# A change to a kernel

A Trainium2 kernel in Tile for eight cores. Each change is traced through the code before it is run; then its result is given, and at the end why.

## The inputs

From the reference program:

~~~python
D_MODEL = 1024
BATCH = 1
SEQ = 512
DEPTH = 1
N_MEM = 256
HG_HEADS = 4
HG_DK = 128
HG_DV = 128
ML_HEADS = 4
ML_DK = 128
ML_DV = 128
D_HG = HG_HEADS * HG_DV
D_ML = ML_HEADS * ML_DV
D_MIX = D_HG + D_ML
CHUNK = 64
ML_CONV = 4
FFN_CONV = 3
D_FF = 2816
CA_HEADS = 4
CA_DH = D_MODEL // CA_HEADS
ALPHA = (2.0 * DEPTH) ** 0.25
BETA = (8.0 * DEPTH) ** -0.25
LN_EPS = 1e-5
NEG_BIG = -1e30
IN_SIZES = (HG_HEADS * HG_DK, HG_HEADS * HG_DK, D_HG, D_HG,
            ML_HEADS * ML_DK, ML_HEADS * ML_DK, D_ML, D_ML, ML_HEADS, ML_HEADS)
IN_SPLITS = tuple(int(c) for c in np.cumsum(IN_SIZES)[:-1])
D_IN = int(sum(IN_SIZES))
FG_START = int(sum(IN_SIZES[:-1]))
kernel_name = 'hybrid_hgrn2_mlstm_deepnorm'
_first_inputs = setup_float32
_narrow_inputs = setup_float32
~~~

The reference program's inputs, by name, type and shape, before any split over the cores:

~~~text
x: bfloat16 [1, 512, 1024]
mem: bfloat16 [1, 256, 1024]
w_in: bfloat16 [1, 1024, 4104]
b_in: bfloat16 [1, 4104]
hg_lb_logits: bfloat16 [2, 512]
hg_norm_w: bfloat16 [1, 512]
ml_conv_w: bfloat16 [1, 4, 1024]
ml_conv_b: bfloat16 [1, 1024]
ml_norm_w: bfloat16 [1, 512]
w_out: bfloat16 [1, 1024, 1024]
ln1_g: bfloat16 [1, 1024]
ln1_b: bfloat16 [1, 1024]
ca_wq: bfloat16 [1, 1024, 1024]
ca_wkv: bfloat16 [1, 1024, 2048]
ca_wo: bfloat16 [1, 1024, 1024]
ln2_g: bfloat16 [1, 1024]
ln2_b: bfloat16 [1, 1024]
ffn_w_up: bfloat16 [1, 1024, 5632]
ffn_conv_w: bfloat16 [1, 3, 5632]
ffn_conv_b: bfloat16 [1, 5632]
ffn_w_down: bfloat16 [1, 2816, 1024]
ln3_g: bfloat16 [1, 1024]
ln3_b: bfloat16 [1, 1024]
~~~

## The kernel

This version passes the check below. Parts that the changes do not touch are left out, as marked.

~~~python
import concourse.bass as bass
import concourse.tile as tile
from concourse import mybir
from concourse.kernels.custom_comms import mesh
BF = mybir.dt.bfloat16
F32 = mybir.dt.float32
U16 = mybir.dt.uint16
AL = mybir.AluOpType
AF = mybir.ActivationFunctionType
AX = mybir.AxisListType
ALPHA = 2.0 ** 0.25
EPS = 1e-5
GRP = [list(range(8))]
def input_shard_spec():
    return {}
# ... lines 16 to 21 stand in the diff
    ) as pt, tc.psum_pool(name="pw", bufs=1) as pw:
        x = sb.tile([128, 4, 1024], BF, name="x")
# ... lines 24 to 48 stand in the diff
                in_=ins["w_in"][0, :, bass.ds(ty * 2048 + h * 128 + WOFF[j], 128)].rearrange("(k p) c -> p k c", p=128),
# ... lines 50 to 65 stand in the diff
        vb = sb.tile([128, 128], BF, name="vb")
        S.dma_start(out=vb[:], in_=ins["b_in"][0:1, bass.ds(ty * 2048 + 1024 + h * 128, 128)].broadcast_to([128, 128]))
        load_win(2)
        load_win(3)
        mem = sb.tile([128, 2, 1024], BF, name="mem")
        S.dma_start(out=mem[:], in_=ins["mem"][0].rearrange("(a p) d -> p a d", p=128))
        wk = sb.tile([128, 8, 128], BF, name="wk")
        wv = sb.tile([128, 8, 128], BF, name="wv")
        S.dma_start(out=wk[:], in_=ins["ca_wkv"][0, :, bass.ds(pid * 128, 128)].rearrange("(k p) c -> p k c", p=128))
        S.dma_start(out=wv[:], in_=ins["ca_wkv"][0, :, bass.ds(1024 + pid * 128, 128)].rearrange("(k p) c -> p k c", p=128))
        wout = sb.tile([128, 8, 1024], BF, name="wout")
        wq = sb.tile([128, 8, 1024], BF, name="wq")
# ... lines 78 to 111 stand in the diff
        P.memset(on128[:], 1.0 / 128)
        on1024 = sb.tile([128, 128], BF, name="on1024")
# ... lines 114 to 127 stand in the diff
            for k in range(8):
# ... lines 129 to 143 stand in the diff
                T.matmul(p[:], lhsT=win[j][:, k, 0:128], rhs=xT[:, k, :], start=k == 0, stop=k == 7)
            return p
        def proj_v(j, n):
            pp = []
            for ap in range(2):
                p = ps.tile([128, 2, n], F32, name="mm")
                for aa in range(2):
                    a = ap * 2 + aa
                    for k in range(8):
                        T.matmul(p[:, aa, :], lhsT=xT[:, k, a * 128 : (a + 1) * 128], rhs=win[j][:, k, 0:n], start=k == 0, stop=k == 7)
# ... lines 154 to 369 stand in the diff
                    T.matmul(pB[:, i:4], lhsT=onesq[:], rhs=lf[:, 0 : 4 - i], start=False, stop=i == 3, skip_group_check=True)
                Bs = sa.tile([128, 4], F32, name="Bs")
# ... lines 372 to 433 stand in the diff
                        j = jp * 2 + jj
# ... lines 435 to 461 stand in the diff
            mesh.tile_mesh_alltoall_device(tc, ya[:], y[:].rearrange("p (s r) -> p s r", s=8), replica_groups=GRP)
            kva = sl_.tile([128, 8, 512], BF, name="kva")
            mesh.tile_mesh_allgather_device(tc, kva[:], kvs[:], "R p f -> S p R f", replica_groups=GRP)
            def mm_rows(src, w):
                p = [ps.tile([128, 4, 64], F32, name="mm") for _ in range(2)]
                for kh in range(2):
                    for j in range(8):
                        for k in range(kh * 4, kh * 4 + 4):
                            T.matmul(p[j // 4][:, j % 4, :], lhsT=w[:, k, j * 128 : (j + 1) * 128], rhs=src[:, k, :],
                                     start=k == 0 and j % 4 == 0, stop=k == 7, skip_group_check=True)
                return p
            def layer_norm(p, res, gi, name, mid=None):
                z = sl_.tile([128, 8, 64], BF, name=name + "z")
                z2 = sl_.tile([128, 8, 64], BF, name=name + "z2")
                st = ps.tile([128, 2, 64], F32, name="mm")
                for hf in range(2):
                    sl = slice(hf * 4, hf * 4 + 4)
                    V.scalar_tensor_tensor(z[:, sl], res[:, sl], ALPHA, p[hf][:], op0=AL.mult, op1=AL.add)
                    A.activation(z2[:, sl], z[:, sl], AF.Square)
                    for k in range(hf * 4, hf * 4 + 4):
                        T.matmul(st[:, 0, :], lhsT=on1024[:], rhs=z[:, k, :], start=k == 0, stop=k == 7, skip_group_check=True)
                for k in range(8):
                    T.matmul(st[:, 1, :], lhsT=on1024[:], rhs=z2[:, k, :], start=k == 0, stop=k == 7, skip_group_check=True)
                msq = sl_.tile([128, 64], F32, name=name + "msq")
                A.activation(msq[:], st[:, 0, :], AF.Square)
# ... lines 487 to 489 left out
                V.tensor_tensor(var[:], st[:, 1, :], msq[:], op=AL.subtract)
# ... lines 491 to 503 left out
                for hf in range(2):
                    sl = slice(hf * 4, hf * 4 + 4)
                    V.tensor_tensor(t3[:, sl], t2[:, sl], rstd[:].unsqueeze(1).broadcast_to([128, 4, 64]), op=AL.mult)
                for hf in range(2):
                    sl = slice(hf * 4, hf * 4 + 4)
# ... lines 509 to 517 left out
            psc = [ps.tile([128, 256], F32, name="mm") for _ in range(2)]
# ... lines 519 to 521 left out
            ptp = [pt.tile([128, 2, 128], BF, name="tp") for _ in range(2)]
            pT = sl_.tile([128, 2, 2, 128], BF, name="pT")
            poa = [ps.tile([128, 4, 64], F32, name="mm") for _ in range(2)]
# ... lines 525 to 541 left out
            for hp in range(2):
                for hh in range(2):
                    hd = hp * 2 + hh
                    for j in range(2):
                        for mt in range(2):
                            T.matmul(poa[hp][:, hh * 2 + j, :], lhsT=kva[:, hd * 2 + j, 256 + mt * 128 : 384 + mt * 128],
                                     rhs=pT[:, hp, mt, hh * 64 : hh * 64 + 64], start=mt == 0, stop=mt == 1, skip_group_check=True)
                (V.tensor_copy if hp else A.copy)(oa[:, hp * 4 : hp * 4 + 4], poa[hp][:])
            x2 = layer_norm(mm_rows(oa, wo), x1, 2, "l2", mid=lambda: warm(6))
            A.preload_act_table_set("gelu_apprx_tanh_and_others")
            xg = [sl_.tile([128, 8, 256], BF, name=f"xg{i}") for i in range(2)]
            for kh in range(2):
                mesh.tile_mesh_allgather_device(tc, xg[kh][:], x2[:, kh * 4 : kh * 4 + 4].rearrange("p k r -> p (k r)"),
                                                "R p f -> S p R f", replica_groups=GRP)
            warm(10, rhs=x2[:].rearrange("p k r -> p (k r)"))
            hf_ = [sl_.tile([128, 512], BF, name=f"hffn{i}") for i in range(3)]
            groups = [(i, part) for i in range(3) for part in range(2)]
            pus, accs, gts = [], [], [None] * 3
            def up(g, kh):
                i, part = groups[g]
                w = FW[i]
                if kh == 0:
                    pus.append(ps.tile([128, 512], F32, name="mm"))
                v = xg[kh][:].rearrange("p s (k r) -> p k s r", k=4)
                for k in range(4):
                    kk = kh * 4 + k
                    T.matmul(pus[g][0:w, :], lhsT=wup[:, part, kk, i * 128 : i * 128 + w], rhs=v[:, k], start=kk == 0, stop=kk == 7,
                             skip_group_check=True)
# ... lines 570 to 576 stand in the diff
                V.scalar_tensor_tensor(acc[0:w, 2:512], pu[0:w, 0:510], pbc[0:w, r : r + 1], acc[0:w, 2:512], op0=AL.mult, op1=AL.add)
                accs.append(acc)
            def gelu(i):
                gts[i] = sl_.tile([128, 512], F32, name="gt", bufs=2)
                w = FW[i]
                A.activation(gts[i][0:w, :], accs[2 * i][0:w, :], AF.Gelu_apprx_tanh)
            def hmul(i):
                w = FW[i]
                V.tensor_tensor(hf_[i][0:w, :], gts[i][0:w, :], accs[2 * i + 1][0:w, :], op=AL.mult)
            for g in range(4):
                up(g, 0)
# ... lines 588 to 597 left out
            A.preload_act_table_set("natural_log_exp_and_others")
            pds = []
            def down(ct, i):
                w = FW[i]
                if i == 0:
                    pds.append(ps.tile([128, 512], F32, name="mm"))
                T.matmul(pds[ct][:], lhsT=wdn[0:w, i, ct * 128 : (ct + 1) * 128], rhs=hf_[i][0:w, :], start=i == 0, stop=i == 2,
                         skip_group_check=True)
# ... lines 606 to 620 left out
            pz = [ps.tile([128, 4, 64], F32, name="mm") for _ in range(2)]
# ... lines 622 to 627 left out
                pfin = pt.tile([64, 4, 128], BF, name="tp")
# ... lines 629 to 634 left out
~~~

## The check

Each version is built for the chip and then run in the instruction-level simulator with its race detector on. The run must end, and the outputs must be finite and agree with the reference within bounds. A version can fail by a data race, a semaphore race, a deadlock, NaN or inf, wrong values, a read of memory that it has not written, or a refusal by the build. The simulator fills memory that was never written with NaN and refuses most reads of bytes that still belong to an earlier tile. Tile gives a tile its slot at its first write; tiles of one tag take their slots in the order in which the code first writes them, while other ready work may be reordered; a deadlock over slots is found when the kernel is built.

## Change 1, to the kernel above

~~~diff
--- before.py
+++ after.py
@@ -16,6 +16,7 @@
 def kernel(tc, ins, outs):
     nc = tc.nc
     V, A, P, T, S = nc.vector, nc.scalar, nc.gpsimd, nc.tensor, nc.sync
+    PE_, ACT_, DVE_ = mybir.EngineType.PE, mybir.EngineType.Activation, mybir.EngineType.DVE
     out = outs[0]
     with tc.sbuf_pool(name="sb", bufs=1) as sb, tc.psum_pool(name="ps", bufs=5) as ps, tc.psum_pool(
         name="pt", bufs=2
@@ -24,25 +25,21 @@
         xv = ins["x"][0].rearrange("(a p) d -> p a d", p=128)
         for a in range(4):
             S.dma_start(out=x[:, a, :], in_=xv[:, a, :])
-        A.preload_act_table_set("natural_log_exp_and_others")
         ones = sb.tile([128, 512], BF, name="ones")
         P.memset(ones[:], 1.0)
         ident = sb.tile([128, 128], BF, name="ident")
         P.affine_select(ident[:], ones[:, 0:128], pattern=[[1, 128]], compare_op=AL.is_equal, fill=0.0, base=0, channel_multiplier=-1)
-        pa = sb.tile([32, 128], BF, name="pa")
-        V.memset(pa[:], 0.0)
-        pb = sb.tile([48, 128], BF, name="pb")
-        pbw = sb.tile([4, 2, 352], BF, name="pbw")
         scratch = pw.tile([128, 512], F32, name="scratch")
         def warm(n, rhs=None):
             for _ in range(n):
                 T.matmul(scratch[:], lhsT=ones[:, 0:128], rhs=ones[:] if rhs is None else rhs, start=True, stop=True, skip_group_check=True)
+        warm(6)
         pid = nc.partition_id()
         h = pid % 4
         ty = pid // 4
         WN = [133, 128, 128, 128]
         win = [sb.tile([128, 8, WN[j]], BF, name=f"win{j}") for j in range(4)]
-        WOFF = [512 + ty * 512, 0, 1024 - ty * 512, 1536]
+        WOFF = [512 + ty * 512, 1024 - ty * 1024, ty * 512, 1536]
         def load_win(j):
             S.dma_start(
                 out=win[j][:, :, 0:128],
@@ -50,16 +47,15 @@
             )
         load_win(0)
         A.dma_start(out=win[0][:, :, 128:133], in_=ins["w_in"][0, :, bass.ds(4096 + h, 5)].rearrange("(k p) c -> p k c", p=128))
-        P.dma_start(
+        pa = sb.tile([16, 128], BF, name="pa")
+        A.dma_start(
             out=pa[0:4, :],
             in_=ins["b_in"][0, bass.ds(ty * 2048, 2048)].rearrange("(a b) -> a b", a=4)[:, bass.ds(h * 128, 128)],
         )
-        P.dma_start(out=pa[4:6, :], in_=ins["hg_lb_logits"][:, bass.ds(h * 128, 128)])
-        P.dma_start(out=pa[6:7, :], in_=ins["hg_norm_w"][:, bass.ds(h * 128, 128)])
-        P.dma_start(out=pa[7:8, :], in_=ins["ml_norm_w"][:, bass.ds(h * 128, 128)])
-        for m in range(2):
-            P.dma_start(out=pa[8 + 4 * m : 12 + 4 * m, :], in_=ins["ml_conv_w"][0, :, bass.ds(512 * m + h * 128, 128)])
-        P.dma_start(out=pa[16:18, :], in_=ins["ml_conv_b"][0].rearrange("(m b) -> m b", m=2)[:, bass.ds(h * 128, 128)])
+        A.dma_start(out=pa[4:12, :], in_=ins["ml_conv_w"][0].rearrange("j (m b) -> (j m) b", b=512)[:, bass.ds(h * 128, 128)])
+        A.dma_start(out=pa[12:14, :], in_=ins["ml_conv_b"][0].rearrange("(m b) -> m b", m=2)[:, bass.ds(h * 128, 128)])
+        A.dma_start(out=pa[14:16, :], in_=ins["hg_lb_logits"][:, bass.ds(h * 128, 128)])
+        A.preload_act_table_set("natural_log_exp_and_others")
         load_win(1)
         gb = sb.tile([128, 5], BF, name="gb")
         S.dma_start(out=gb[:], in_=ins["b_in"][0:1, bass.ds(4096 + h, 5)].broadcast_to([128, 5]))
@@ -78,34 +74,49 @@
         wo = sb.tile([128, 8, 1024], BF, name="wo")
         def load_big(t, name):
             v = ins[name][0].rearrange("(k p) c -> p k c", p=128)
-            S.dma_start(out=t[:, 0:4], in_=v[:, 0:4])
-            S.dma_start(out=t[:, 4:8], in_=v[:, 4:8])
+            for i in range(4):
+                S.dma_start(out=t[:, i * 2 : i * 2 + 2], in_=v[:, i * 2 : i * 2 + 2])
         load_big(wout, "w_out")
         load_big(wq, "ca_wq")
         load_big(wo, "ca_wo")
         FW = [128, 128, 96]
         wup = sb.tile([128, 2, 8, 352], BF, name="wup")
-        for part in range(2):
-            S.dma_start(
-                out=wup[:, part],
-                in_=ins["ffn_w_up"][0, :, bass.ds(part * 2816 + pid * 352, 352)].rearrange("(k p) c -> p k c", p=128),
-            )
+        for kh in range(2):
+            for part in range(2):
+                S.dma_start(
+                    out=wup[:, part, kh * 4 : kh * 4 + 4],
+                    in_=ins["ffn_w_up"][0, kh * 512 : kh * 512 + 512, bass.ds(part * 2816 + pid * 352, 352)].rearrange("(k p) c -> p k c", p=128),
+                )
         wdn = sb.tile([128, 3, 1024], BF, name="wdn")
         for i in range(3):
             S.dma_start(out=wdn[0 : FW[i], i, :], in_=ins["ffn_w_down"][0, bass.ds(pid * 352 + i * 128, FW[i]), :])
+        onesq = sb.tile([128, 128], F32, name="onesq")
+        P.memset(onesq[:], 1.0)
+        identf = sb.tile([128, 128], F32, name="identf")
+        P.affine_select(identf[:], onesq[:], pattern=[[1, 128]], compare_op=AL.is_equal, fill=0.0, base=0, channel_multiplier=-1)
+        trif = sb.tile([128, 128], F32, name="trif")
+        P.affine_select(trif[:], onesq[:], pattern=[[1, 128]], compare_op=AL.is_ge, fill=0.0, base=0, channel_multiplier=-1)
+        pb = sb.tile([50, 128], BF, name="pb")
+        pbw = sb.tile([4, 2, 352], BF, name="pbw")
+        P.dma_start(out=pb[48:49, :], in_=ins["hg_norm_w"][:, bass.ds(h * 128, 128)])
+        P.dma_start(out=pb[49:50, :], in_=ins["ml_norm_w"][:, bass.ds(h * 128, 128)])
+        P.dma_start(out=pbw[0:3], in_=ins["ffn_conv_w"][0].rearrange("j (m c) -> j m c", m=2)[:, :, bass.ds(pid * 352, 352)])
+        P.dma_start(out=pbw[3:4], in_=ins["ffn_conv_b"].rearrange("o (m c) -> o m c", m=2)[:, :, bass.ds(pid * 352, 352)])
         for i, n in enumerate(["ln1_g", "ln1_b", "ln2_g", "ln2_b", "ln3_g", "ln3_b"]):
             P.dma_start(out=pb[i * 8 : i * 8 + 8, :], in_=ins[n][0].rearrange("(a b) -> a b", a=8))
-        P.dma_start(out=pbw[0:3], in_=ins["ffn_conv_w"][0].rearrange("j (m c) -> j m c", m=2)[:, :, bass.ds(pid * 352, 352)])
-        P.dma_start(out=pbw[3:4], in_=ins["ffn_conv_b"].rearrange("o (m c) -> o m c", m=2)[:, :, bass.ds(pid * 352, 352)])
-        causal = sb.tile([128, 128], BF, name="causal")
-        P.affine_select(causal[:], ones[:, 0:128], pattern=[[1, 128]], compare_op=AL.is_ge, fill=0.0, base=0, channel_multiplier=-1)
+        reset = sb.tile([128, 512], BF, name="reset")
+        P.memset(reset[:], 1.0)
+        P.memset(reset[:].rearrange("p (c t) -> p c t", t=64)[:, :, 0:1], 0.0)
+        zerof = sb.tile([128, 128], F32, name="zerof")
+        P.memset(zerof[:], 0.0)
+        cmask = sb.tile([128, 128], F32, name="cmask")
+        P.affine_select(cmask[:], zerof[:], pattern=[[1, 128]], compare_op=AL.is_ge, fill=1e30, base=0, channel_multiplier=-1)
+        negbig = sb.tile([128, 512], BF, name="negbig")
+        P.memset(negbig[:], -1e30)
         mpair = sb.tile([128, 4, 128], BF, name="mpair")
         P.affine_select(mpair[:], ones[:].rearrange("p (a b) -> p a b", a=4), pattern=[[0, 4], [1, 128]], compare_op=AL.is_ge,
                         fill=0.0, base=0, channel_multiplier=-1)
         P.memset(mpair[0:64, :, 64:128], 0.0)
-        reset = sb.tile([128, 512], BF, name="reset")
-        P.memset(reset[:], 1.0)
-        P.memset(reset[:].rearrange("p (c t) -> p c t", t=64)[:, :, 0:1], 0.0)
         onesf = sb.tile([128, 1], F32, name="onesf")
         P.memset(onesf[:], 1.0)
         on128 = sb.tile([128, 128], BF, name="on128")
@@ -114,14 +125,6 @@
         P.memset(on1024[:], 1.0 / 1024)
         epsc = sb.tile([128, 1], F32, name="epsc")
         P.memset(epsc[:], EPS)
-        negbig = sb.tile([128, 512], BF, name="negbig")
-        P.memset(negbig[:], -1e30)
-        onesq = sb.tile([128, 128], F32, name="onesq")
-        P.memset(onesq[:], 1.0)
-        identf = sb.tile([128, 128], F32, name="identf")
-        P.affine_select(identf[:], onesq[:], pattern=[[1, 128]], compare_op=AL.is_equal, fill=0.0, base=0, channel_multiplier=-1)
-        trif = sb.tile([128, 128], F32, name="trif")
-        P.affine_select(trif[:], onesq[:], pattern=[[1, 128]], compare_op=AL.is_ge, fill=0.0, base=0, channel_multiplier=-1)
         xT = sb.tile([128, 8, 512], BF, name="xT")
         for a in range(4):
             tp = pt.tile([128, 8, 128], BF, name="tp")
@@ -129,15 +132,13 @@
                 T.transpose(tp[:, k, :], x[:, a, k * 128 : (k + 1) * 128], ident[:])
             V.tensor_copy(xT[:, 0:4, a * 128 : (a + 1) * 128], tp[:, 0:4, :])
             A.copy(xT[:, 4:8, a * 128 : (a + 1) * 128], tp[:, 4:8, :])
-        xr = sb.tile([128, 8, 64], BF, name="xr")
-        V.tensor_copy(xr[:], xT[:, :, bass.ds(pid * 64, 64)])
         y = sb.tile([128, 512], BF, name="y")
         kvs = sb.tile([128, 512], BF, name="kvs")
-        pc = sb.tile([128, 32], F32, name="pc")
+        pc = sb.tile([128, 16], F32, name="pc")
         gbf = sb.tile([128, 5], F32, name="gbf")
-        pbc = sb.tile([128, 128], F32, name="pbc")
+        pbc = sb.tile([128, 74], F32, name="pbc")
         gx = [sb.tile([128, 8, 64], BF, name=f"gx{i}") for i in range(6)]
-        PE_, ACT_ = mybir.EngineType.PE, mybir.EngineType.Activation
+        xr = sb.tile([128, 8, 64], BF, name="xr")
         def proj_T(j):
             p = ps.tile([128, 512], F32, name="mm")
             for k in range(8):
@@ -154,216 +155,221 @@
                 pp.append(p)
             return pp
         def params_a():
-            pap = pt.tile([128, 32], BF, name="tp")
-            T.transpose(pap[:], pa[:], ident[0:32, 0:32])
+            pap = pt.tile([128, 16], BF, name="tp")
+            T.transpose(pap[:], pa[:], ident[0:16, 0:16])
             V.tensor_copy(pc[:], pap[:])
-            V.tensor_copy(gbf[:], gb[:])
         def params_b():
-            pbp = pt.tile([128, 128], BF, name="tp")
-            T.transpose(pbp[:, 0:48], pb[:], ident[0:48, 0:48])
+            pbp = pt.tile([128, 74], BF, name="tp")
+            T.transpose(pbp[:, 0:50], pb[:], ident[0:50, 0:50])
             for part in range(2):
                 for i in range(3):
-                    r = 48 + (part * 3 + i) * 4
+                    r = 50 + (part * 3 + i) * 4
                     T.transpose(pbp[0 : FW[i], r : r + 4], pbw[:, part, i * 128 : i * 128 + FW[i]], ident[0:4, 0:4])
-            V.tensor_copy(pbc[:, 0:56], pbp[:, 0:56])
-            V.tensor_copy(pbc[0:96, 56:60], pbp[0:96, 56:60])
-            V.tensor_copy(pbc[:, 60:68], pbp[:, 60:68])
-            V.tensor_copy(pbc[0:96, 68:72], pbp[0:96, 68:72])
+            V.tensor_copy(pbc[:, 0:58], pbp[:, 0:58])
+            V.tensor_copy(pbc[0:96, 58:62], pbp[0:96, 58:62])
+            V.tensor_copy(pbc[:, 62:70], pbp[:, 62:70])
+            V.tensor_copy(pbc[0:96, 70:74], pbp[0:96, 70:74])
             for i in range(6):
                 P.tensor_copy(gx[i][:], pbc[:, i * 8 : i * 8 + 8].unsqueeze(2).broadcast_to([128, 8, 64]))
-        def sigmoid(sa, pin, nbias, name, dt=BF):
-            e = sa.tile([128, 512], F32, name="e_" + name)
-            A.activation(e[:], pin, AF.Exp, bias=nbias, scale=-1.0)
-            V.tensor_scalar(e[:], e[:], 1e18, None, op0=AL.min)
-            return e
-        def sigmoid2(sa, e, name, dt=BF):
-            l = sa.tile([128, 512], F32, name="l_" + name)
-            A.activation(l[:], e[:], AF.Ln, bias=1.0)
-            s = sa.tile([128, 512], dt, name="s_" + name)
-            A.activation(s[:], l[:], AF.Exp, scale=-1.0)
-            return s
-        def kv_tr(memT, a):
+        def kv_tr(memT, a, engs):
             tp = pt.tile([128, 8, 128], BF, name="tp")
             for k in range(8):
                 T.transpose(tp[:, k, :], mem[:, a, k * 128 : (k + 1) * 128], ident[:])
             sl = slice(a * 128, a * 128 + 128)
-            V.tensor_copy(memT[:, 0:4, sl], tp[:, 0:4])
-            A.copy(memT[:, 4:8, sl], tp[:, 4:8])
-        def kv_mm(memT):
+            for i, e in enumerate(engs):
+                (A.copy if e == "A" else V.tensor_copy)(memT[:, i * 4 : i * 4 + 4, sl], tp[:, i * 4 : i * 4 + 4])
+        def kv_k(memT):
             p = ps.tile([128, 512], F32, name="mm")
             for k in range(8):
-                T.matmul(p[:, 0:256], lhsT=wk[:, k, :], rhs=memT[:, k, :], start=k == 0, stop=k == 7)
+                T.matmul(p[:, 0:256], lhsT=wk[:, k, :], rhs=memT[:, k, :], start=k == 0, stop=k == 7, skip_group_check=True)
+            return p
+        def kv_v(memT, p):
             for a in range(2):
                 for k in range(8):
                     T.matmul(p[:, 256 + a * 128 : 384 + a * 128], lhsT=memT[:, k, a * 128 : (a + 1) * 128], rhs=wv[:, k, :],
-                             start=k == 0, stop=k == 7)
-            return p
+                             start=k == 0, stop=k == 7, skip_group_check=True)
+        HV = [slice(0, 256), slice(256, 512)]
+        CS = [slice(0, 4), slice(4, 8)]
         with tc.If(pid < 4) as cmp:
-            with tc.sbuf_pool(name="arm", bufs=1) as sa, tc.manual_schedule(engines={PE_, ACT_}):
+            with tc.sbuf_pool(name="arm", bufs=1) as sa, tc.manual_schedule(engines={PE_, ACT_, DVE_}):
+                t512 = lambda n, dt=F32: sa.tile([128, 512], dt, name=n)
                 vblk = sa.tile([128, 4, 2, 128], BF, name="vblk")
+                at = sa.tile([128, 4, 128], BF, name="at")
                 P.memset(vblk[0:64, :, 1, :], 0.0)
                 P.memset(vblk[64:128, :, 0, :], 0.0)
-                at = sa.tile([128, 4, 128], BF, name="at")
                 P.memset(at[:], 0.0)
-                pf = proj_T(0)
                 params_a()
                 nb = sa.tile([128, 4], F32, name="nb")
                 V.tensor_scalar(nb[:], pc[:, 0:4], -1.0, None, op0=AL.mult)
                 lbt = sa.tile([128, 8], F32, name="lbt")
-                V.tensor_tensor(lbt[:, 0:1], pc[:, 5:6], pc[:, 4:5], op=AL.subtract)
-                V.tensor_tensor(lbt[:, 1:2], pc[:, 4:5], pc[:, 5:6], op=AL.subtract)
+                V.tensor_tensor(lbt[:, 0:1], pc[:, 15:16], pc[:, 14:15], op=AL.subtract)
+                V.tensor_tensor(lbt[:, 1:2], pc[:, 14:15], pc[:, 15:16], op=AL.subtract)
                 V.tensor_scalar(lbt[:, 0:2], lbt[:, 0:2], 40.0, None, op0=AL.min)
                 A.activation(lbt[:, 2:4], lbt[:, 0:2], AF.Exp)
                 A.activation(lbt[:, 4:6], lbt[:, 2:4], AF.Ln, bias=1.0)
                 A.activation(lbt[:, 0:2], lbt[:, 4:6], AF.Exp, scale=-1.0)
                 V.tensor_scalar(lbt[:, 6:7], lbt[:, 1:2], -1.0, None, op0=AL.mult)
-                ef = sigmoid(sa, pf[:], nb[:, 1:2], "f")
-                sig = sigmoid2(sa, ef, "f", F32)
-                lf = sa.tile([128, 512], F32, name="lf")
-                A.activation(lf[:], sig[:], AF.Ln, scale=lbt[:, 1:2], bias=lbt[:, 0:1])
-                kin = sa.tile([128, 512], BF, name="kin")
-                V.tensor_scalar(kin[:], sig[:], lbt[:, 6:7], lbt[:, 1:2], op0=AL.mult, op1=AL.add)
-                pq = proj_T(1)
-                eq = sigmoid(sa, pq[:], nb[:, 0:1], "q")
+                V.tensor_copy(xr[:], xT[:, :, bass.ds(pid * 64, 64)])
+                pf = proj_T(0)
+                ef, l_f, sig, lf, kin = t512("ef"), t512("l_f"), t512("sig"), t512("lf"), t512("kin", BF)
+                for sl in HV:
+                    A.activation(ef[:, sl], pf[:, sl], AF.Exp, bias=nb[:, 1:2], scale=-1.0)
+                    V.tensor_scalar(ef[:, sl], ef[:, sl], 1e18, None, op0=AL.min)
+                for sl in HV:
+                    A.activation(l_f[:, sl], ef[:, sl], AF.Ln, bias=1.0)
+                for sl in HV:
+                    A.activation(sig[:, sl], l_f[:, sl], AF.Exp, scale=-1.0)
+                    P.tensor_scalar(kin[:, sl], sig[:, sl], lbt[:, 6:7], lbt[:, 1:2], op0=AL.mult, op1=AL.add)
+                for sl in HV:
+                    A.activation(lf[:, sl], sig[:, sl], AF.Ln, scale=lbt[:, 1:2], bias=lbt[:, 0:1])
+                pvv = proj_v(1, 128)
+                vs = sa.tile([128, 4, 128], BF, name="vs")
+                for ap in range(2):
+                    cs = slice(ap * 2, ap * 2 + 2)
+                    V.tensor_tensor(vs[:, cs], pvv[ap][:], vb[:].unsqueeze(1).broadcast_to([128, 2, 128]), op=AL.add)
+                    P.tensor_copy(vblk[0:64, cs, 0, :], vs[0:64, cs])
+                    P.tensor_copy(vblk[64:128, cs, 1, :], vs[64:128, cs])
                 b = sa.tile([128, 8, 64], F32, name="b")
                 df = sa.tile([128, 8, 64], F32, name="df")
                 bf_ = b[:].rearrange("p c t -> p (c t)")
-                for hf in range(2):
-                    sl = slice(hf * 256, hf * 256 + 256)
-                    cs = slice(hf * 4, hf * 4 + 4)
+                for sl, cs in zip(HV, CS):
                     V.tensor_tensor_scan(bf_[:, sl], reset[:, sl], lf[:, sl], 0.0, op0=AL.mult, op1=AL.add)
                     V.tensor_tensor(df[:, cs], b[:, cs], b[:, cs, 31:32].broadcast_to([128, 4, 64]), op=AL.subtract)
-                sq_ = sigmoid2(sa, eq, "q")
-                qs = sa.tile([128, 512], BF, name="qs")
-                V.scalar_tensor_tensor(qs[:], pq[:], pc[:, 0:1], sq_[:], op0=AL.add, op1=AL.mult)
                 e1 = sa.tile([128, 8, 64], BF, name="e1")
                 e2 = sa.tile([128, 8, 64], BF, name="e2")
-                ke = sa.tile([128, 512], BF, name="ke")
-                qe = sa.tile([128, 512], BF, name="qe")
-                for hf in range(2):
-                    cs = slice(hf * 4, hf * 4 + 4)
-                    sl = slice(hf * 256, hf * 256 + 256)
-                    A.activation(e2[:, cs], df[:, cs], AF.Exp, scale=-1.0)
-                    A.activation(e1[:, cs], df[:, cs], AF.Exp)
-                    V.tensor_tensor(ke[:, sl], kin[:, sl], e2[:, cs].rearrange("p c t -> p (c t)"), op=AL.mult)
-                    V.tensor_tensor(qe[:, sl], qs[:, sl], e1[:, cs].rearrange("p c t -> p (c t)"), op=AL.mult)
+                ke, qe = t512("ke", BF), t512("qe", BF)
+                eq, l_q, sq_, qs = t512("eq"), t512("l_q"), t512("sq_", BF), t512("qs", BF)
+                pq = proj_T(2)
+                A.activation(e2[:, CS[0]], df[:, CS[0]], AF.Exp, scale=-1.0)
+                V.tensor_tensor(ke[:, HV[0]], kin[:, HV[0]], e2[:, CS[0]].rearrange("p c t -> p (c t)"), op=AL.mult)
+                A.activation(eq[:], pq[:], AF.Exp, bias=nb[:, 0:1], scale=-1.0)
+                A.activation(e2[:, CS[1]], df[:, CS[1]], AF.Exp, scale=-1.0)
+                V.tensor_tensor(ke[:, HV[1]], kin[:, HV[1]], e2[:, CS[1]].rearrange("p c t -> p (c t)"), op=AL.mult)
+                V.tensor_scalar(eq[:], eq[:], 1e18, None, op0=AL.min)
                 g2 = sa.tile([128, 8], F32, name="g2")
                 g1 = sa.tile([128, 8], F32, name="g1")
                 g3 = sa.tile([128, 8], F32, name="g3")
                 A.activation(g2[:], df[:, :, 63], AF.Exp)
                 A.activation(g1[:], b[:, :, 63], AF.Exp)
                 A.activation(g3[:], b[:, :, 31], AF.Exp)
-                pvv = proj_v(2, 128)
-                vs = sa.tile([128, 4, 128], BF, name="vs")
-                for ap in range(2):
-                    cs = slice(ap * 2, ap * 2 + 2)
-                    V.tensor_tensor(vs[:, cs], pvv[ap][:], vb[:].unsqueeze(1).broadcast_to([128, 2, 128]), op=AL.add)
-                    P.tensor_copy(vblk[0:64, cs, 0, :], vs[0:64, cs])
-                    P.tensor_copy(vblk[64:128, cs, 1, :], vs[64:128, cs])
                 pg = proj_T(3)
                 memT = sa.tile([128, 8, 256], BF, name="memT")
                 keT = sa.tile([128, 4, 128], BF, name="keT")
                 kvc = sa.tile([128, 8, 128], F32, name="kvc")
-                pat = ps.tile([128, 4, 128], F32, name="mm")
+                pkv = []
                 for half in range(2):
                     ktp = pt.tile([128, 2, 128], BF, name="tp")
                     for aa in range(2):
                         a = half * 2 + aa
                         T.transpose(ktp[:, aa, :], ke[:, a * 128 : (a + 1) * 128], ident[:])
                     V.tensor_copy(keT[:, half * 2 : half * 2 + 2], ktp[:])
-                    for aa in range(2):
-                        a = half * 2 + aa
-                        T.matmul(pat[:, a, :], lhsT=ke[:, a * 128 : (a + 1) * 128], rhs=qe[:, a * 128 : (a + 1) * 128], start=True, stop=True)
-                    pkv = ps.tile([128, 4, 128], F32, name="mm")
+                for half in range(2):
+                    p = ps.tile([128, 4, 128], F32, name="mm")
                     for aa in range(2):
                         pr = half * 2 + aa
-                        T.matmul(pkv[:, aa * 2 : aa * 2 + 2, :], lhsT=keT[:, pr, :], rhs=vblk[:, pr], start=True, stop=True)
-                    V.tensor_tensor(kvc[:, half * 4 : half * 4 + 4, :], pkv[:],
-                                    g2[:, half * 4 : half * 4 + 4].unsqueeze(2).broadcast_to([128, 4, 128]), op=AL.mult)
-                V.copy_predicated(at[:], mpair[:].bitcast(U16), pat[:])
-                eg = sigmoid(sa, pg[:], nb[:, 3:4], "g")
-                kv_tr(memT, 0)
-                kv_tr(memT, 1)
-                sg = sigmoid2(sa, eg, "g")
-                gw = sa.tile([128, 512], BF, name="gw")
-                gs = sa.tile([128, 512], BF, name="gs")
+                        T.matmul(p[:, aa * 2 : aa * 2 + 2, :], lhsT=keT[:, pr, :], rhs=vblk[:, pr], start=True, stop=True)
+                    V.tensor_tensor(kvc[:, CS[half], :], p[:], g2[:, CS[half]].unsqueeze(2).broadcast_to([128, 4, 128]), op=AL.mult)
+                A.activation(l_q[:], eq[:], AF.Ln, bias=1.0)
+                A.activation(sq_[:], l_q[:], AF.Exp, scale=-1.0)
+                for sl, cs in zip(HV, CS):
+                    A.activation(e1[:, cs], df[:, cs], AF.Exp)
+                kv_tr(memT, 0, "AA")
                 sst = sa.tile([128, 8, 128], F32, name="sst")
                 ssb = sa.tile([128, 8, 128], BF, name="ssb")
-                for c in range(1, 8):
-                    if c == 1:
-                        src = kvc[:, 0, :]
-                    else:
-                        prev = kvc[:, 0, :] if c == 2 else sst[:, c - 1, :]
-                        V.scalar_tensor_tensor(sst[:, c, :], prev, g1[:, c - 1 : c], kvc[:, c - 1, :], op0=AL.mult, op1=AL.add)
-                        src = sst[:, c, :]
-                    A.activation(ssb[:, c, :], src, AF.Copy, scale=g3[:, c : c + 1])
+                def rec(c):
+                    prev = kvc[:, 0, :] if c == 2 else sst[:, c - 1, :]
+                    V.scalar_tensor_tensor(sst[:, c, :], prev, g1[:, c - 1 : c], kvc[:, c - 1, :], op0=AL.mult, op1=AL.add)
+                def cast(c):
+                    A.activation(ssb[:, c, :], kvc[:, 0, :] if c == 1 else sst[:, c, :], AF.Copy, scale=g3[:, c : c + 1])
+                rec(2)
+                rec(3)
+                V.scalar_tensor_tensor(qs[:], pq[:], pc[:, 0:1], sq_[:], op0=AL.add, op1=AL.mult)
+                for sl, cs in zip(HV, CS):
+                    V.tensor_tensor(qe[:, sl], qs[:, sl], e1[:, cs].rearrange("p c t -> p (c t)"), op=AL.mult)
+                pat = ps.tile([128, 4, 128], F32, name="mm")
+                for a in range(4):
+                    T.matmul(pat[:, a, :], lhsT=ke[:, a * 128 : (a + 1) * 128], rhs=qe[:, a * 128 : (a + 1) * 128], start=True, stop=True)
+                eg, l_g, sg, gs, gw = t512("eg"), t512("l_g"), t512("sg", BF), t512("gs", BF), t512("gw", BF)
+                A.activation(eg[:], pg[:], AF.Exp, bias=nb[:, 3:4], scale=-1.0)
+                P.tensor_scalar(eg[:], eg[:], 1e18, None, op0=AL.min)
+                rec(4)
+                kv_tr(memT, 1, "AV")
+                rec(5)
+                V.copy_predicated(at[:], mpair[:].bitcast(U16), pat[:])
+                pkk = kv_k(memT)
+                kv_v(memT, pkk)
+                for c in range(1, 4):
+                    cast(c)
+                rec(6)
+                A.activation(l_g[:], eg[:], AF.Ln, bias=1.0)
+                rec(7)
+                A.activation(sg[:], l_g[:], AF.Exp, scale=-1.0)
+                for c in range(4, 8):
+                    cast(c)
+                params_b()
                 V.scalar_tensor_tensor(gs[:], pg[:], pc[:, 3:4], sg[:], op0=AL.add, op1=AL.mult)
-                V.tensor_scalar(gw[:], gs[:], pc[:, 6:7], None, op0=AL.mult)
-                pkk = kv_mm(memT)
-                V.tensor_copy(kvs[:], pkk[:])
-                params_b()
+                V.tensor_scalar(gw[:], gs[:], pbc[:, 48:49], None, op0=AL.mult)
                 po = ps.tile([128, 4, 128], F32, name="mm")
                 for a in range(4):
-                    T.matmul(po[:, a, :], lhsT=vs[:, a, :], rhs=at[:, a, :], start=True, stop=False, skip_group_check=True)
-                    for par in range(2):
-                        c = 2 * a + par
-                        if c == 0:
-                            continue
-                        T.matmul(po[:, a, par * 64 : par * 64 + 64], lhsT=ssb[:, c, :], rhs=qe[:, c * 64 : c * 64 + 64],
-                                 start=False, stop=True, skip_group_check=True)
+                    T.matmul(po[:, a, :], lhsT=vs[:, a, :], rhs=at[:, a, :], start=a == 0, stop=False, skip_group_check=True)
+                for c in range(1, 8):
+                    T.matmul(po[:, c // 2, c % 2 * 64 : c % 2 * 64 + 64], lhsT=ssb[:, c, :], rhs=qe[:, c * 64 : c * 64 + 64],
+                             start=False, stop=True, skip_group_check=True)
                 pof = po[:].rearrange("p a t -> p (a t)")
-                sq = sa.tile([128, 512], BF, name="sq")
+                sq, y1, ls, rs = t512("sq", BF), t512("y1", BF), t512("ls"), t512("rs", BF)
                 A.activation(sq[:], pof, AF.Square)
-                y1 = sa.tile([128, 512], BF, name="y1")
                 V.tensor_tensor(y1[:], pof, gw[:], op=AL.mult)
                 pss = ps.tile([128, 512], F32, name="mm")
                 T.matmul(pss[:], lhsT=on128[:], rhs=sq[:], start=True, stop=True)
-                ls = sa.tile([128, 512], F32, name="ls")
                 A.activation(ls[:], pss[:], AF.Ln, bias=epsc[:])
-                rs = sa.tile([128, 512], BF, name="rs")
+                warm(6)
                 A.activation(rs[:], ls[:], AF.Exp, scale=-0.5)
+                V.tensor_copy(kvs[:], pkk[:])
                 V.tensor_tensor(y[:], y1[:], rs[:], op=AL.mult)
         with cmp.Else():
-            with tc.sbuf_pool(name="arm", bufs=1) as sa, tc.manual_schedule(engines={PE_, ACT_}):
-                pvv = proj_v(0, 133)
+            with tc.sbuf_pool(name="arm", bufs=1) as sa, tc.manual_schedule(engines={PE_, ACT_, DVE_}):
+                t512 = lambda n, dt=F32: sa.tile([128, 512], dt, name=n)
+                v1 = sa.tile([128, 4, 129], BF, name="v1")
+                P.memset(v1[:, :, 128:129], 1.0)
+                pad = [sa.tile([128, 516], BF, name=f"pad{m}") for m in range(2)]
+                for m in range(2):
+                    P.memset(pad[m][:, 0:4], 0.0)
                 params_a()
+                V.tensor_copy(gbf[:], gb[:])
+                nbo = sa.tile([128, 1], F32, name="nbo")
+                V.tensor_scalar(nbo[:], pc[:, 3:4], -1.0, None, op0=AL.mult)
                 dg = sa.tile([128, 8, 128], BF, name="dg")
                 for j in range(8):
-                    V.tensor_scalar(dg[:, j, :], ident[:], pc[:, 8 + j : 9 + j], None, op0=AL.mult)
-                nb = sa.tile([128, 4], F32, name="nb")
-                V.tensor_scalar(nb[:, 0:1], pc[:, 3:4], -1.0, None, op0=AL.mult)
-                V.tensor_scalar(nb[:, 1:3], pc[:, 16:18], -1.0, None, op0=AL.mult)
+                    V.tensor_scalar(dg[:, j, :], ident[:], pc[:, 4 + j : 5 + j], None, op0=AL.mult)
+                pvv = proj_v(0, 133)
                 xf = sa.tile([128, 4], F32, name="xf")
                 ig = sa.tile([128, 4], F32, name="ig")
-                v1 = sa.tile([128, 4, 129], BF, name="v1")
-                P.memset(v1[:, :, 128:129], 1.0)
                 for ap in range(2):
                     cs = slice(ap * 2, ap * 2 + 2)
                     V.tensor_scalar(xf[:, cs], pvv[ap][:, :, 132], gbf[:, 4:5], None, op0=AL.add)
-                    V.tensor_scalar(ig[:, cs], pvv[ap][:, :, 128], gbf[:, 0:1], None, op0=AL.add)
                 tg = sa.tile([128, 4, 4], F32, name="tg")
                 A.activation(tg[:, 0], xf[:], AF.Abs)
                 A.activation(tg[:, 1], tg[:, 0], AF.Exp, scale=-1.0)
                 A.activation(tg[:, 2], tg[:, 1], AF.Ln, bias=1.0)
+                A.preload_act_table_set("silu_and_others")
                 V.tensor_scalar(tg[:, 3], xf[:], 0.0, None, op0=AL.min)
+                for ap in range(2):
+                    cs = slice(ap * 2, ap * 2 + 2)
+                    V.tensor_scalar(ig[:, cs], pvv[ap][:, :, 128], gbf[:, 0:1], None, op0=AL.add)
                 lf = sa.tile([128, 4], F32, name="lf")
                 V.tensor_tensor(lf[:], tg[:, 3], tg[:, 2], op=AL.subtract)
+                vt = sa.tile([128, 4, 128], F32, name="vt")
                 for ap in range(2):
                     cs = slice(ap * 2, ap * 2 + 2)
-                    V.tensor_tensor(v1[:, cs, 0:128], pvv[ap][:, :, 0:128], vb[:].unsqueeze(1).broadcast_to([128, 2, 128]), op=AL.add)
-                pads, qk = [], []
-                def pad_evac(m, pp):
-                    pad = sa.tile([128, 516], BF, name=f"pad{m}")
-                    P.memset(pad[:, 0:4], 0.0)
-                    A.activation(pad[:, 4:516], pp[:], AF.Identity, bias=pc[:, m : m + 1])
-                    pads.append(pad)
+                    V.tensor_tensor(vt[:, cs], pvv[ap][:, :, 0:128], vb[:].unsqueeze(1).broadcast_to([128, 2, 128]), op=AL.add)
+                vm = sa.tile([128, 4], F32, name="vm")
                 def conv(m):
                     pcv = ps.tile([128, 512], F32, name="mm")
                     for j in range(4):
-                        T.matmul(pcv[:], lhsT=dg[:, m * 4 + j, :], rhs=pads[m][:, 1 + j : 513 + j], start=j == 0, stop=j == 3)
+                        T.matmul(pcv[:], lhsT=dg[:, j * 2 + m, :], rhs=pad[m][:, 1 + j : 513 + j], start=j == 0, stop=j == 3)
                     return pcv
-                ppq = proj_T(1)
-                pad_evac(0, ppq)
+                pq = proj_T(1)
+                A.activation(pad[0][:, 4:516], pq[:], AF.Identity, bias=pc[:, 0:1])
                 pB = pt.tile([128, 8], F32, name="tp")
                 T.matmul(pB[:, 0:4], lhsT=trif[:], rhs=lf[:, 0:4], start=True, stop=False, skip_group_check=True)
                 for i in range(1, 4):
@@ -372,62 +378,60 @@
                 V.tensor_copy(Bs[:], pB[:, 0:4])
                 u = sa.tile([128, 4], F32, name="u")
                 V.tensor_tensor(u[:], ig[:], Bs[:], op=AL.subtract)
-                dgu = sa.tile([128, 4, 128], F32, name="dgu")
-                for i in range(4):
-                    V.tensor_scalar(dgu[:, i, :], identf[:], u[:, i : i + 1], None, op0=AL.mult)
-                ppk = proj_T(2)
-                pad_evac(1, ppk)
+                V.tensor_reduce(vm[:], vt[:], axis=AX.X, op=AL.add)
+                V.tensor_scalar(vm[:], vm[:], 1.0 / 128, None, op0=AL.mult)
+                for a in range(4):
+                    P.tensor_scalar(v1[:, a, 0:128], vt[:, a, :], vm[:, a : a + 1], None, op0=AL.subtract)
+                pk = proj_T(2)
+                A.activation(pad[1][:, 4:516], pk[:], AF.Identity, bias=pc[:, 1:2])
                 pU = ps.tile([128, 512], F32, name="mm")
                 for i in range(4):
-                    T.matmul(pU[:, i * 128 : (i + 1) * 128], lhsT=onesq[:], rhs=dgu[:, i, :], start=True, stop=True, skip_group_check=True)
-                Mx = sa.tile([128, 512], F32, name="Mx")
+                    T.matmul(pU[:, i * 128 : (i + 1) * 128], lhsT=u[:, i : i + 1].broadcast_to([128, 128]), rhs=identf[:], start=True, stop=True, skip_group_check=True)
+                Mx = t512("Mx")
                 V.tensor_tensor_scan(Mx[:], pU[:], negbig[:], -1e30, op0=AL.max, op1=AL.max)
                 pcq = conv(0)
-                eq = sigmoid(sa, pcq[:], nb[:, 1:2], "q")
+                q_, k_ = t512("q_", BF), t512("k_", BF)
+                A.activation(q_[:], pcq[:], AF.Silu, bias=pc[:, 12:13])
                 pck = conv(1)
-                ek = sigmoid(sa, pck[:], nb[:, 2:3], "k")
-                sq_ = sigmoid2(sa, eq, "q")
-                q_ = sa.tile([128, 512], BF, name="q_")
-                V.scalar_tensor_tensor(q_[:], pcq[:], pc[:, 16:17], sq_[:], op0=AL.add, op1=AL.mult)
+                A.activation(k_[:], pck[:], AF.Silu, bias=pc[:, 13:14])
+                A.preload_act_table_set("natural_log_exp_and_others")
+                po = proj_T(3)
                 W = [sa.tile([128, 512 - 128 * i], BF, name=f"W{i}") for i in range(4)]
                 wa = sa.tile([128, 4, 512], F32, name="wa")
                 for i in range(4):
                     n = 512 - 128 * i
-                    V.tensor_scalar(wa[:, i, 0:n], Mx[:, i * 128 :], u[:, i : i + 1], 0.0, op0=AL.subtract, op1=AL.max)
-                sk_ = sigmoid2(sa, ek, "k")
-                k_ = sa.tile([128, 512], BF, name="k_")
-                V.scalar_tensor_tensor(k_[:], pck[:], pc[:, 17:18], sk_[:], op0=AL.add, op1=AL.mult)
-                for i in range(4):
-                    n = 512 - 128 * i
+                    V.scalar_tensor_tensor(wa[:, i, 0:128], Mx[:, i * 128 : i * 128 + 128], u[:, i : i + 1], cmask[:], op0=AL.subtract, op1=AL.max)
+                    if i < 3:
+                        V.tensor_scalar(wa[:, i, 128:n], Mx[:, i * 128 + 128 :], u[:, i : i + 1], 0.0, op0=AL.subtract, op1=AL.max)
                     A.activation(W[i][:], wa[:, i, 0:n], AF.Exp, scale=-1.0)
-                    P.tensor_tensor(W[i][:, 0:128], W[i][:, 0:128], causal[:], op=AL.mult)
-                pgo = proj_T(3)
-                eo = sigmoid(sa, pgo[:], nb[:, 0:1], "o")
                 memT = sa.tile([128, 8, 256], BF, name="memT")
-                kv_tr(memT, 0)
+                kv_tr(memT, 0, "VV")
                 pM = pt.tile([128, 8], F32, name="tp")
                 for i in range(4):
                     T.matmul(pM[:, i : i + 1], lhsT=Mx[0:1, i * 128 : (i + 1) * 128], rhs=onesf[0:1, :], start=True, stop=True, skip_group_check=True)
+                eo, l_o, so, gw = t512("eo"), t512("l_o"), t512("so", BF), t512("gw", BF)
+                A.activation(eo[:], po[:], AF.Exp, bias=nbo[:], scale=-1.0)
+                P.tensor_scalar(eo[:], eo[:], 1e18, None, op0=AL.min)
+                pS = [ps.tile([128, 512], F32, name="mm") for _ in range(3)]
+                Sv = [pS[0][:, 0:512], pS[1][:, 0:384], pS[2][:, 0:256], pS[2][:, 256:384]]
+                Pm = []
+                for i in range(4):
+                    T.matmul(Sv[i], lhsT=k_[:, i * 128 : (i + 1) * 128], rhs=q_[:, i * 128 :], start=True, stop=True, skip_group_check=True)
+                for i in range(4):
+                    pm = sa.tile([128, 512 - 128 * i], BF, name=f"pm{i}")
+                    V.scalar_tensor_tensor(pm[:], Sv[i], 128.0 ** -0.5, W[i][:], op0=AL.mult, op1=AL.mult)
+                    Pm.append(pm)
+                kv_tr(memT, 1, "VA")
                 ms = sa.tile([128, 4], F32, name="ms")
                 V.tensor_tensor(ms[:], Bs[:], pM[:, 0:4], op=AL.add)
-                Pm = []
-                for i in range(4):
-                    n = 512 - 128 * i
-                    pS = ps.tile([128, 512], F32, name="mm")
-                    T.matmul(pS[:, 0:n], lhsT=k_[:, i * 128 : (i + 1) * 128], rhs=q_[:, i * 128 :], start=True, stop=True)
-                    pm = sa.tile([128, n], BF, name=f"pm{i}")
-                    V.scalar_tensor_tensor(pm[:], pS[:, 0:n], 128.0 ** -0.5, W[i][:], op0=AL.mult, op1=AL.mult)
-                    Pm.append(pm)
-                kv_tr(memT, 1)
-                pkk = kv_mm(memT)
-                V.tensor_copy(kvs[:], pkk[:])
-                params_b()
                 expnm = sa.tile([128, 4], F32, name="expnm")
                 A.activation(expnm[:], ms[:], AF.Exp, scale=-1.0)
-                so = sigmoid2(sa, eo, "o")
-                gw = sa.tile([128, 512], BF, name="gw")
-                V.tensor_scalar(gw[:], so[:], pc[:, 7:8], None, op0=AL.mult)
-                pns, sms, mvs = [], [], []
+                V.tensor_scalar(expnm[:], expnm[:], 1e17, None, op0=AL.min)
+                A.activation(l_o[:], eo[:], AF.Ln, bias=1.0)
+                A.activation(so[:], l_o[:], AF.Exp, scale=-1.0)
+                pkk = kv_k(memT)
+                params_b()
+                pns = []
                 for jp in range(2):
                     pn = ps.tile([128, 2, 129], F32, name="mm")
                     for jj in range(2):
@@ -435,27 +439,39 @@
                         for i in range(j + 1):
                             T.matmul(pn[:, jj, :], lhsT=Pm[i][:, (j - i) * 128 : (j - i + 1) * 128], rhs=v1[:, i, :], start=i == 0, stop=i == j)
                     pns.append(pn)
+                kv_v(memT, pkk)
+                V.tensor_scalar(gw[:], so[:], pbc[:, 49:50], None, op0=AL.mult)
+                den = sa.tile([128, 4], F32, name="den")
+                dsq = sa.tile([128, 4], F32, name="dsq")
+                ssq = sa.tile([128, 4], F32, name="ssq")
+                tot = sa.tile([128, 4], F32, name="tot")
+                lt = sa.tile([128, 4], F32, name="lt")
+                rn = sa.tile([128, 4], F32, name="rn")
+                junk = sa.tile([128, 128], BF, name="junk", bufs=2)
+                mv = sa.tile([128, 2, 2], F32, name="mv")
                 for jp in range(2):
-                    pn = pns[jp]
-                    sm = sa.tile([128, 16], F32, name=f"sm{jp}")
-                    mv = sa.tile([128, 2, 2], F32, name=f"mv{jp}")
-                    A.activation(sm[:, 14:16], pn[:, :, 128], AF.Abs)
-                    V.tensor_tensor(sm[:, 0:2], sm[:, 14:16], expnm[:, jp * 2 : jp * 2 + 2], op=AL.max)
-                    V.reciprocal(sm[:, 2:4], sm[:, 0:2])
+                    cs = slice(jp * 2, jp * 2 + 2)
+                    A.activation(den[:, cs], pns[jp][:, :, 128], AF.Abs)
+                    V.tensor_tensor(den[:, cs], den[:, cs], expnm[:, cs], op=AL.max)
+                    V.scalar_tensor_tensor(dsq[:, cs], den[:, cs], EPS, den[:, cs], op0=AL.mult, op1=AL.mult)
+                    A.activation(junk[:], pns[jp][:, 0, 0:128], AF.Square, accum_out=ssq[:, jp * 2 : jp * 2 + 1])
+                    bs = sa.tile([128, 6], F32, name=f"bs{jp}")
+                    V.bn_stats(bs[:], pns[jp][:, 1, 0:128])
+                    V.bn_aggr(mv[:, jp, :], bs[:])
+                    V.tensor_tensor(tot[:, jp * 2 + 1 : jp * 2 + 2], mv[:, jp, 1:2], dsq[:, jp * 2 + 1 : jp * 2 + 2], op=AL.add)
+                    V.scalar_tensor_tensor(tot[:, jp * 2 : jp * 2 + 1], ssq[:, jp * 2 : jp * 2 + 1], 1.0 / 128, dsq[:, jp * 2 : jp * 2 + 1], op0=AL.mult, op1=AL.add)
+                    A.activation(lt[:, cs], tot[:, cs], AF.Ln)
+                    A.activation(rn[:, cs], lt[:, cs], AF.Exp, scale=-0.5)
+                warm(4)
+                yl = sa.tile([128, 4, 128], BF, name="yl")
+                for jp in range(2):
+                    pyT = pt.tile([128, 256], BF, name="tp")
+                    A.activation(yl[:, jp * 2, :], pns[jp][:, 0, 0:128], AF.Copy, scale=rn[:, jp * 2 : jp * 2 + 1])
+                    V.tensor_scalar(yl[:, jp * 2 + 1, :], pns[jp][:, 1, 0:128], rn[:, jp * 2 + 1 : jp * 2 + 2], None, op0=AL.mult)
                     for jj in range(2):
-                        bs = sa.tile([128, 6], F32, name=f"bs{jp}{jj}")
-                        V.bn_stats(bs[:], pn[:, jj, 0:128])
-                        V.bn_aggr(mv[:, jj, :], bs[:])
-                    V.tensor_tensor(sm[:, 4:6], sm[:, 2:4], sm[:, 2:4], op=AL.mult)
-                    V.tensor_tensor(sm[:, 6:8], mv[:, :, 1], sm[:, 4:6], op=AL.mult)
-                    A.activation(sm[:, 8:10], sm[:, 6:8], AF.Ln, bias=epsc[:])
-                    A.activation(sm[:, 10:12], sm[:, 8:10], AF.Exp, scale=-0.5)
-                    V.tensor_tensor(sm[:, 12:14], sm[:, 10:12], sm[:, 2:4], op=AL.mult)
-                    yl = sa.tile([128, 2, 128], BF, name=f"yl{jp}")
-                    pyT = pt.tile([128, 256], BF, name="tp")
-                    for jj in range(2):
-                        V.tensor_scalar(yl[:, jj, :], pn[:, jj, 0:128], mv[:, jj, 0:1], sm[:, 12 + jj : 13 + jj], op0=AL.subtract, op1=AL.mult)
-                        T.transpose(pyT[:, jj * 128 : (jj + 1) * 128], yl[:, jj, :], ident[:])
+                        T.transpose(pyT[:, jj * 128 : (jj + 1) * 128], yl[:, jp * 2 + jj, :], ident[:])
+                    if jp == 0:
+                        V.tensor_copy(kvs[:], pkk[:])
                     V.tensor_tensor(y[:, jp * 256 : jp * 256 + 256], pyT[:], gw[:, jp * 256 : jp * 256 + 256], op=AL.mult)
         with tc.sbuf_pool(name="late", bufs=1) as sl_, tc.manual_schedule(engines={PE_, ACT_, mybir.EngineType.DVE}):
             ya = sl_.tile([128, 8, 64], BF, name="ya")
@@ -570,7 +586,7 @@
             def conv_ffn(g):
                 i, part = groups[g]
                 w, pu = FW[i], pus[g]
-                r = 48 + (part * 3 + i) * 4
+                r = 50 + (part * 3 + i) * 4
                 acc = sl_.tile([128, 512], F32, name=f"acc{part}", bufs=2)
                 A.activation(acc[0:w, :], pu[0:w, :], AF.Identity, scale=pbc[0:w, r + 2 : r + 3], bias=pbc[0:w, r + 3 : r + 4])
                 V.scalar_tensor_tensor(acc[0:w, 1:512], pu[0:w, 0:511], pbc[0:w, r + 1 : r + 2], acc[0:w, 1:512], op0=AL.mult, op1=AL.add)
~~~

### Trace

1. The diff, hunk by hunk.
   - Head: adds `DVE_`, moves the table preload, adds `warm(6)` on `scratch`; `pa` becomes 16 rows, loaded on the ACT queue; `WOFF` is changed.
   - Constants: `load_big` and `wup` are split into more DMAs; `pb` grows to 50 rows; `cmask`, `zerof` are new; `causal` goes.
   - Before the branch: the copy into `xr` is removed and its tile is declared later; `pc` has 16 columns, `pbc` 74.
   - Helpers: `params_a`, `params_b`, `kv_tr`, `kv_k`, `kv_v`; both `sigmoid` helpers go.
   - The `tc.If(pid < 4)` arm is rewritten, with DVE under the manual schedule.
   - The `Else` arm is rewritten: Silu, centred `v1`, three shared `pS` tiles, new normalisation.
   - `conv_ffn`: the row base moves from 48 to 50.

2. Weight offsets. For ty=0 `WOFF` is 512, 1024, 0, 1536; the arm uses `proj_T(0)` for f, `proj_v(1, 128)` for v, `proj_T(2)` for q and `proj_T(3)` for g, which fits the input order q, f, v, g. For ty=1 it is 1024, 0, 512, 1536, added to 2048: v, q, k, o, as `proj_v(0, 133)`, `proj_T(1)`, `proj_T(2)`, `proj_T(3)` want. This closes.

3. Are all 16 rows of `pa` written now that its memset is gone? Rows 0:4, 4:12, 12:14 and 14:16 are loaded. Convolution row is 4+2j+m; `dg[:, j]` takes `pc[:, 4 + j]`, and `conv` reads `dg[:, j * 2 + m]`. First trip j=0, m=0 gives row 4; the last, j=3, m=1, gives row 11. Bias columns 12 and 13 and logits 14 and 15 match their readers.

4. `params_b`. Rows 0:48 come from the norms, 48 and 49 from the two norm weights. `r = 50 + (part * 3 + i) * 4` gives 50, 54, 58, then 62, 66, 70. The copies cover 0:58 in full, 58:62 on 96 partitions, 62:70 in full, 70:74 on 96. `conv_ffn` reads only `0:w`, and w is 96 at i=2. Every bf16 transpose starts at an even column and has an even count, which is the paired-word condition the Trainium skill gives on its PSUM page. `gw` reads columns 48 or 49 after `params_b` in DVE order.

5. `wup` has four loads: kh selects 512 source rows, which make four k blocks, and both parts are covered. `load_big` covers 0:2 up to 6:8. No gap is left.

6. PSUM slots in the first arm, five for "mm". Both `pvv` tiles and `pf` are read out before `pq` is written. At the two key-value tiles only `pq` and `pg` are also live; `qs` reads `pq` before `pat`; `pkk`, `pg`, `po` and `pss` fit at the end. The "tp" tiles are copied out directly after each set of transposes. No first write waits on a later instruction in the code.

7. Slots in the second arm. `pvv` is finished before `pq`; `pq`, `pk`, `pU`, `pcq` and `pck` are each read soon after they are written. `po` is read by `eo` before the three `pS` tiles, then `pkk` and two `pn` make three. For "tp", `pM` stays live across `kv_tr(memT, 1, "VA")`, which makes two of two, and `ms` reads `pM` before `params_b`. No slot cycle appears.

8. Does the new `po` start flag lose sums? At a=0 `start=a == 0` clears the bank's bits, as the Trainium skill's PSUM page states for `first_mm`. The matmuls for a=1..3 find clear bits on disjoint columns and overwrite; c=1..7 then accumulate on set bits. `kv_v` clears bits after `kv_k` is complete, and only bits, so columns 0:256 keep their data. `Sv[2]` and `Sv[3]` each take one matmul and add nothing.

9. New arithmetic. `lhsT=u[:, i : i + 1].broadcast_to([128, 128])` against `identf` yields u[n] in every row, as the removed `dgu` did. `cmask` holds 0 where column ≥ partition and 1e30 elsewhere, so the exponential gives 0 there, replacing `causal`. `vt` minus its row mean makes the numerator mean zero; `tot` is variance plus EPS·den², with den limited to 1e17, so dsq stays near 1e29. These agree with the former form. GpSimd's new `tensor_scalar` calls read SBUF only.

10. `xr`. Removed from before the branch: `V.tensor_copy(xr[:], xT[:, :, bass.ds(pid * 64, 64)])`. Does each core still perform it? The added copy stands after `lbt[:, 6:7]` inside `with tc.If(pid < 4) as cmp:`. Cores 0 to 3 run it; core 3 copies columns 192:256.

11. The same question for core 4, which takes `cmp.Else()`. From `params_a()`, its writes go to `gbf`, `nbo`, `dg`, `xf`, `ig`, `tg`, `lf`, `vt`, `pad`, `Bs`, `u`, `vm`, `v1`, `Mx`, `q_`, `k_`, `W`, `wa`, `memT`, `Pm`, the normalisation tiles, `kvs`, `gw` and `y`. None goes to `xr`. `params_b` fills `gx`, not `xr`. The diff and printed context cover the arm to its last `y` write, and after it come `ya` and the all-to-all. So cores 4 to 7 reach the common section with `xr` unwritten.

12. Is `xr` read there? The call of the first `layer_norm` is among the left-out lines. `xr` holds this core's 64 rows of transposed x in the residual shape [128, 8, 64], and the printed second call passes `x1` as its residual, so the first takes the input residual. No printed line reads `xr` otherwise. The consuming line is `V.scalar_tensor_tensor(z[:, sl], res[:, sl], ALPHA, p[hf][:], op0=AL.mult, op1=AL.add)`, on every core. `sb` has `bufs=1` and `xr` its own tag, so no earlier tile supplies the bytes.

13. Weighing. Slots, accumulation flags, column maps and the centred normalisation hold. The riskiest remaining operands, the `silu_and_others` name and the step-0 stationary read, show no fault in the printed lines. The missing `xr` write on cores 4 to 7 is certain on every schedule. The forecast is a read of never-written memory in the first residual add.

Verdict before the run: it reads memory that it has not written, or goes out of bounds (chance of passing: 5 in 100).

### Result

The version read memory that it had not written, or went out of bounds.

~~~text
concourse.bass_interp.WorkerFailure: Worker process crashed during simulation: 5 (exit code 1), 6 (exit code 1), 7 (exit code 1), 8 (exit code 1)
Worker 5 raised RuntimeError: Attempt to read data for sbuf tensor xr_274 (id: 50) accessed memory that's uninitialized
(The other workers' errors are in this exception's `raised`, and on stderr.)
~~~

## Trying a fix

Steps 10 to 12 found this. The message's `xr_274` is `xr`, unwritten on the `cmp.Else()` cores; failing workers 5 to 8 are likely cores 4 to 7. A repair must fill `xr` in that arm, keeping the copy inside the branch as the change intended.

~~~diff
--- before.py
+++ after.py
@@ -342,4 +342,5 @@
                 for j in range(8):
                     V.tensor_scalar(dg[:, j, :], ident[:], pc[:, 4 + j : 5 + j], None, op0=AL.mult)
+                V.tensor_copy(xr[:], xT[:, :, bass.ds(pid * 64, 64)])
                 pvv = proj_v(0, 133)
                 xf = sa.tile([128, 4], F32, name="xf")
~~~

Both arms now write all 512 elements per partition of `xr` before the join; the offset runs from 256 to 448 on cores 4 to 7, inside the 512 columns of `xT`. The copy needs no new tile or PSUM slot and waits only for `xT`, so it closes no cycle. The remaining risk is a fault in the late section, such as wrong values, that the early stop hid; the trace found none. Chance of passing: 88 in 100.

The patched version passed the check.

The run confirms that one added copy in the Else arm lets the whole of change 1 pass the check; the patched version was not run on a chip. The patch cures the fault: cores 4 to 7 now write `xr` themselves, and no part of the change is given up. The copy takes a fixed place in the DVE order, ahead of the reads of `pvv`. The try said that a repair must fill `xr` in that arm, which is too strict: a copy before the branch as in the kernel before the change, or after the join ahead of the first read would also supply the bytes.

## Why change 1 failed

Bytes that a VectorE instruction such as the residual add reads after the join must have been written on whichever path ran, be it before the branch, in the arm or after the join ahead of the read; this follows from the code's branch and from the simulator's refusal of such a read of unwritten memory. Before the change the copy stood ahead of `tc.If(pid < 4)` and served both arms. On a chip the failing version (not run there) would use whatever SBUF held as `xr`, likely the first residual, so half the cores would compute their first residual add from wrong data.

The trace in hindsight. The forecast was right. Step 11 decided it: the Else arm was walked write by write and `xr` was not among them; step 10 placed the moved copy in the other arm. One detail is false: step 9 says den is limited to 1e17, but the code clamps only `expnm`, and `den` is the larger of that and an absolute value, so the clamp alone does not bound `dsq`. Step 11's list of writes also leaves out a few tiles, such as `pc`, `eo`, `l_o` and `so`; none of them is `xr`, so its conclusion stands. Step 12 rested partly on left-out lines, inferring the reader from the residual's shape and `x1` in the second call; the message confirms that `xr` is read, though not by which instruction. Because the patched version adds only the `xr` copy, its pass settles for the check the doubts about slots, the `start=a == 0` flag, `silu_and_others` and the broadcast stationary operand.

To carry over. When a write moves from before an If/Else into an arm, check that on the path through the other arm, too, something writes the tile before any read after the join.
